# A change to a kernel

A Trainium2 kernel in raw Bass. Each change is traced through the code before it is run; then its result is given, and at the end why.

## The inputs

From the reference program:

~~~python
D_MODEL = 1024
BATCH = 1
SEQ = 256
DEPTH = 1
DEC_BATCH = 1
DEC_SEQ = 1024
PAST_LEN = 256
GRID_W = 64
EPS = 1e-6
D_HY = 512
HY_SHORT = 3
N_BANDS = 8
FILT_EMB = 1 + 2 * N_BANDS
FILT_HID = 64
DECAY_SLOW = -math.log(1e-2) / 1.5
DECAY_FAST = -math.log(1e-2) / 0.3
D_FN = 512
N_FN_GROUPS = 4
FN_GROUP = D_FN // N_FN_GROUPS
D_RG = 1024
N_RG_BLOCKS = 8
RG_BLOCK = D_RG // N_RG_BLOCKS
RG_CONV = 4
RG_C = 8.0
D_FF = -(-8 * D_MODEL // (3 * 256)) * 256
D_IN = 3 * D_HY + D_FN + 2 * D_RG + 3 * D_MODEL
SPLITS = (3 * D_HY, 3 * D_HY + D_FN, 3 * D_HY + D_FN + D_RG, 3 * D_HY + D_FN + 2 * D_RG)
kernel_name = 'hybrid_hyena_fnet_rglru_prefix_step'
_drawn_inputs = setup_inputs
def setup_inputs(seed: int = 0) -> dict:
    key = jax.random.key(seed)
    ks = iter(jax.random.split(key, 48))
    def nrm(shape, scale):
        return jax.random.normal(next(ks), shape, jnp.float32) * scale
    D = D_MODEL
    lam_u = jax.random.uniform(next(ks), (DEPTH, 2, D_RG), jnp.float32, 0.9, 0.999)
    return {
        'x_prompt': nrm((BATCH, SEQ, D), 1.0),
        'x_sample': nrm((DEC_BATCH, DEC_SEQ, D), 1.0),
        'c': nrm((DEC_BATCH, D), 1.0),
        'state_rglru': nrm((DEC_BATCH, DEPTH, 2, D_RG), 0.5),
        'c_ctx': nrm((D,), 1.0),
        'norm1_g': 1.0 + nrm((DEPTH, D), 0.02),
        'norm2_g': 1.0 + nrm((DEPTH, D), 0.02),
        'w_ada': nrm((DEPTH, D, 6 * D), 0.5 * D ** -0.5),
        'b_ada': nrm((DEPTH, 6 * D), 0.01),
        'w_in': nrm((DEPTH, D, D_IN), D ** -0.5),
        'hy_conv_w': nrm((DEPTH, HY_SHORT, 3 * D_HY), HY_SHORT ** -0.5),
        'hy_conv_b': nrm((DEPTH, 3 * D_HY), 0.01),
        'hy_f_w1': nrm((DEPTH, FILT_EMB, FILT_HID), FILT_EMB ** -0.5),
        'hy_f_b1': nrm((DEPTH, FILT_HID), 0.1),
        'hy_f_w2': nrm((DEPTH, FILT_HID, FILT_HID), FILT_HID ** -0.5),
        'hy_f_b2': nrm((DEPTH, FILT_HID), 0.1),
        'hy_f_w3': nrm((DEPTH, FILT_HID, 4 * D_HY), FILT_HID ** -0.5),
        'hy_f_freq': 1.0 + nrm((DEPTH, FILT_HID), 0.1),
        'hy_bias': nrm((DEPTH, 2, D_HY), 0.1),
        'w_a': nrm((DEPTH, D_HY, D), D_HY ** -0.5),
        'w_b': nrm((DEPTH, D_FN, D), D_FN ** -0.5),
        'rg_conv_w': nrm((DEPTH, RG_CONV, D_RG), RG_CONV ** -0.5),
        'rg_conv_b': nrm((DEPTH, D_RG), 0.01),
        'rg_wr': nrm((DEPTH, 2, N_RG_BLOCKS, RG_BLOCK, RG_BLOCK), RG_BLOCK ** -0.5),
        'rg_br': nrm((DEPTH, 2, D_RG), 0.01),
        'rg_wi': nrm((DEPTH, 2, N_RG_BLOCKS, RG_BLOCK, RG_BLOCK), RG_BLOCK ** -0.5),
        'rg_bi': nrm((DEPTH, 2, D_RG), 0.01),
        'rg_lam': jnp.log(lam_u) - jnp.log1p(-lam_u),
        'w_c': nrm((DEPTH, D_RG, D), D_RG ** -0.5),
        'w_o': nrm((DEPTH, D, D), D ** -0.5),
        'w_gu': nrm((DEPTH, D, 2 * D_FF), D ** -0.5),
        'w_down': nrm((DEPTH, D_FF, D), D_FF ** -0.5),
        'final_g': 1.0 + nrm((D,), 0.02),
    }
def setup_inputs(seed=0):
    import zlib
    import numpy as np
    out = dict(_drawn_inputs(seed))
    spreads = {}
    factors = {'state_rglru': 8.0,
     'norm1_g': 3.687,
     'norm2_g': 8.0,
     'rg_br': 29.325,
     'rg_bi': 26.166,
     'final_g': 7.554,
     'rg_conv_b': 6.258}
    for name, (base, spread) in spreads.items():
        noise = np.random.default_rng([zlib.crc32(name.encode()), seed]).standard_normal(out[name].shape)
        drawn = base * np.exp(spread * noise) if base else spread * noise
        out[name] = __import__('jax').numpy.asarray(drawn.astype(out[name].dtype))
    for name, factor in factors.items():
        out[name] = (out[name] * factor).astype(out[name].dtype)
    return out
~~~

## The kernel

This version passes the check below. Parts that the changes do not touch are left out, as marked.

~~~python
import math
from contextlib import ExitStack
import numpy as np
import concourse.bass as bass
from concourse import mybir
F32 = mybir.dt.float32
F32R = mybir.dt.float32r
ALU = mybir.AluOpType
ACT = mybir.ActivationFunctionType
AX_X = mybir.AxisListType.X
P = 128
D = 1024
KD = D // P
LAT, CTX = 1024, 256
T = LAT + CTX
NL, NC = LAT // P, CTX // P
NT = NL + NC
PIECES = [(0, 512, 0), (512, 1024, 0), (1024, 1280, 1)]
SEQS = [(0, LAT, 0), (LAT, T, 1)]
D_HY = 512
CH = D_HY // P
# ... lines 22 to 36 left out
MIX_BANKS = 5
# ... lines 38 to 43 left out
R_CONV, R_CONVB, R_BR, R_BI, R_ST = 512, 516, 517, 519, 521
# ... lines 45 to 47 left out
L2_TILE0 = TILES_L1
# ... lines 49 to 139 left out
        for out, terms, first in ((w[i], terms_w, None), (x[i], terms_x, temp(12 + s))):
            sums.append((out, [(a, c) for a, c in terms if abs(c) > 1e-9], first))
    for k in range(4):
        for out, terms, first in sums:
# ... lines 144 to 155 left out
class Chain:
    def __init__(self, eng, sem):
        self.eng, self.sem, self.n = eng, sem, 0
# ... lines 159 to 167 left out
    def add(self, ins):
        ins.then_inc(self.sem, 1)
        self.n += 1
    def settle(self):
        if self.n:
            self.eng.wait_ge(self.sem, self.n)
    def restart(self):
        self.settle()
        if self.n:
            self.eng.sem_clear(self.sem)
        self.n = 0
# ... lines 179 to 181 left out
    def add(self, out, a, b):
        self.chain.loose(self.dve.tensor_tensor(out, a, b, ALU.add))
# ... lines 184 to 191 left out
class MixUnits:
# ... lines 193 to 196 left out
    def bank(self, j):
        return j % MIX_BANKS
    def nth(self, it, j):
        b = j % MIX_BANKS
        return it * self.uses(b) + (self.base[b] + j // MIX_BANKS)
    def after(self, passes):
        return [self.base[b] + passes * self.uses(b) for b in range(MIX_BANKS)]
def places(buf, width, first=0):
# ... lines 205 to 234 left out
def build_program(nc, dr):
    ctx = ExitStack()
    with ctx:
        def sem(name):
            return ctx.enter_context(nc.semaphore(name))
        def sb(stack, name, shape, dt=F32):
            return stack.enter_context(nc.sbuf_tensor(name, shape, dt))
# ... lines 242 to 244 left out
        st = ExitStack()
# ... lines 246 to 262 left out
        sp_w = sb(ctx, "sp_w", [P, 6, 2 * KD])
# ... lines 264 to 277 left out
        st = ExitStack()
# ... lines 279 to 281 left out
        rstd_ctx = x_sq[1][:, LAT:T]
# ... lines 283 to 290 left out
        st = ExitStack()
# ... lines 292 to 299 left out
        ss_k = sb(st, "ss_k", [P, 2, P])
        taps_sq_b = kstage[:, 0:2 * NT, :]
        st.close()
# ... lines 303 to 314 stand in the diff
        fn_ch = sb(st, "fn_ch", [P, 4, P])
        fn_t = sb(st, "fn_t", [P, NT, 2, P])
        fn_u = sb(st, "fn_u", [P, NT, P])
# ... lines 318 to 320 left out
        fn_y = fn_u[:, :, :].rearrange("p n c -> p (n c)")
        fn_tmp = fn_c[:, :, :, :].rearrange("p n d c -> p (n d) c")
        st = ExitStack()
# ... lines 324 to 341 left out
        st = ExitStack()
# ... lines 343 to 352 left out
        wo_first.append(sb(early, "wo_first1", [P, D], F32R))
# ... lines 354 to 362 left out
        st = ExitStack()
# ... lines 364 to 367 left out
        st = ExitStack()
        wf_hi = list(w_hi) + [sb(st, f"wf_hi{s}", [P, D], F32R) for s in range(2, 6)]
        wf_lo = list(w_lo) + [sb(st, f"wf_lo{s}", [P, D], F32R) for s in range(2, 6)]
        last = ExitStack()
# ... lines 372 to 386 left out
        rpack_in = [sem(f"rpack_in{s}") for s in range(2)]
        fn_const_in, fn_in, hy_const_in = sem("fn_const_in"), sem("fn_in"), sem("hy_const_in")
# ... lines 389 to 392 left out
        k_stored, zc_stored = sem("k_stored"), sem("zc_stored")
        zb_stored, za_stored, gate_stored = sem("zb_stored"), sem("za_stored"), sem("gate_stored")
# ... lines 395 to 399 left out
        mix_free = [sem(f"mix_free{b}") for b in range(MIX_BANKS)]
# ... lines 401 to 405 left out
        csilu_set = sem("csilu_set")
        arg_ready = sem("arg_ready")
        sin_ready = sem("sin_ready")
# ... lines 409 to 415 stand in the diff
        f_bias_set = sem("f_bias_set")
        u_ready, hi_ready, h_ready = sem("u_ready"), sem("hi_ready"), sem("h_ready")
        u_act = sem("u_act")
# ... lines 419 to 421 left out
        ss_ready = sem("ss_ready")
        fa_ready = sem("fa_ready")
        k_ready = sem("k_ready")
# ... lines 425 to 431 stand in the diff
        z_ready = sem("z_ready")
        zhi_ready, z_split = sem("zhi_ready"), sem("z_split")
# ... lines 434 to 446 left out
        FILT_UNIT = (0, 1, 2, 4, 5, 6)
        SQUARES_UNIT = 3
        ROW_UNIT = tuple(range(7, 7 + 2 * ROWS_FIRST, 2))
# ... lines 450 to 454 left out
        u2 = MixUnits(u1_last.after(1), 12 + 5 + 3 + 12)
        RG_UNIT, FN1_UNIT, FN2_UNIT = (0, 12 + 5 + 3), 12, 12 + 5
        u3 = MixUnits(u2.after(KD // 2), 2 * (3 + 6 + 5))
        out_base = u3.after(CH)
# ... lines 459 to 468 left out
        def raw_z(n):
# ... lines 470 to 473 left out
            slot, nth = n % 2, 1 if n < 2 else n // 2
            return zraw[slot], zraw_in[slot], 16 * nth, 0 if n < 2 else n - 1
        use0 = OUT_TILE0 + 1
        LAST_INVERSE = (u3.bank(14 + 13), u3.nth(CH - 1, 14 + 13) + 1)
# ... lines 478 to 486 left out
        def _(sp):
            def load_tile(t, slot):
                sp.dma_start(w_raw[slot][:], stream[t]).then_inc(raw_in[slot], 16)
            def load_ahead(t, slot):
                sp.wait_ge(split_done, t + 1)
                load_tile(t + 2, slot)
# ... lines 493 to 507 left out
            sp.wait_ge(ada_row_ready, 1)
            for g in range(2):
# ... lines 510 to 515 stand in the diff
                sp.dma_start(decay[:], dr["decay"][i]).then_inc(decay_in, 16)
            def l1_pass(i, last):
                load_ahead(2 * i, 0)
# ... lines 519 to 522 left out
                sp.dma_start(dr["hy_s"][2 * i], hout[0][:]).then_inc(hy_stored[0], 16)
                load_ahead(2 * i + 1, 1)
# ... lines 525 to 529 left out
                sp.dma_start(dr["hy_s"][2 * i + 1], hout[1][:]).then_inc(hy_stored[1], 16)
# ... lines 531 to 533 left out
            with sp.Fori(0, 7) as i:
                l1_pass(i, False)
            l1_pass(7, True)
            sp.wait_ge(mod_ready, ROWS_FIRST + 8)
            sp.wait_ge(k_stored, 16 * 9)
# ... lines 539 to 572 stand in the diff
                    sp.wait_ge(z_split, splits)
                sp.dma_start(buf[:], src).then_inc(loaded, 16)
            def load_side(n, src):
# ... lines 576 to 581 left out
            z_src = [dr["zb_s"][c] for c in range(4)] + [dr["zc_s"][n] for n in range(8)] + \
# ... lines 583 to 585 left out
            def l3_pass(c, last):
                t = 6 * c + L3_TILE0
                for order in range(2):
                    load_ahead(t + 3 * order, 3 * order % 2)
                    sp.wait_ge(z_ready, 2 * c + (order + 1))
                    sp.dma_start(x_b[:], dr["hy_s"][c + (4 + 4 * order)]).then_inc(xg_in, 16)
                    sp.dma_start(hy_k[:], dr["k_s"][c + 4 * order]).then_inc(k_in, 16)
                    if order == 1 and not last:
                        sp.dma_start(v_b[:], dr["hy_s"][c + 1]).then_inc(v_in, 16)
                    if order == 1 and last:
                        load_z(2, dr["zb_s"][2])
                        load_z(3, dr["zb_s"][3])
                    for g in range(3):
                        j = 3 * order + g
                        if g:
                            load_ahead(t + j, j % 2)
# ... lines 602 to 604 left out
                        if last and order == 1 and g == 1:
                            sp.wait_ge(y_ready, 4 * CH)
                            for n in range(2):
                                load_z(n, dr["zb_s"][n])
# ... lines 609 to 615 left out
            l3_pass(CH - 1, True)
            sp.wait_ge(za_stored, 16 * (1 + CH))
            sp.wait_ge(gate_stored, 16 * (1 + TILES_L3))
            for n in range(4, 12):
# ... lines 620 to 622 left out
                if n % 2:
                    load_ahead(OUT_TILE0 + (n - 5) // 2, (n - 5) // 2 % 2)
            for n in range(12, 16):
                load_z(n, z_src[n])
            for n in range(8):
                load_side(8 + n, gate_src[8 + n])
                load_ahead(OUT_TILE0 + 4 + n, n % 2)
            for n in range(8):
                load_side(16 + n, gate_src[16 + n])
                if n % 2:
                    load_ahead(OUT_TILE0 + 12 + n // 2, n // 2 % 2)
            for m in range(KD):
                sp.wait_ge(m_split, m + 1)
                sp.dma_start(x1[:, m, :], dr["x"][m]).then_inc(x_loaded[m], 16)
                load_ahead(OUT_TILE0 + 16 + m, m % 2)
            sp.dma_start(ident_end[:], dr["ident"]).then_inc(ident_again, 16)
            with sp.Fori(0, FFN_STEPS * FFN_TILES // 2 - 1) as m:
                load_ahead(2 * m + MIX_TILES, 0)
                load_ahead(2 * m + (MIX_TILES + 1), 1)
# ... lines 642 to 649 left out
        def _(pool):
            nc.gpsimd.memset(csilu[:, :, 2:QUAD], 0.0).then_inc(csilu_set, 1)
            nc.gpsimd.memset(ones[:], 1.0).then_inc(consts_set, 1)
            nc.gpsimd.memset(eps[:], EPS).then_inc(consts_set, 1)
# ... lines 654 to 659 stand in the diff
                nc.gpsimd.tensor_tensor(hi[:], w_raw[slot % 2][:], zero_col[:].to_broadcast([P, D]),
                                        ALU.add).then_inc(pool_step, 1)
                pool.wait_ge(pool_step, t + 1)
# ... lines 663 to 666 left out
            with pool.Fori(1, OUT_TILE0 // 2 + 1) as m:
# ... lines 668 to 683 left out
            with pool.Fori(1, FFN_STEPS) as s:
# ... lines 685 to 690 left out
        def _(pe):
            mm = nc.tensor.matmul
            def split_product(out, w_pair, x_pair, first, last):
                mm(out, w_pair[0], x_pair[0], start=first, stop=False)
# ... lines 695 to 711 left out
            def mix_unit(units, it, j):
                b = units.bank(j)
                pe.wait_ge(mix_free[b], units.nth(it, j))
                return mix(b), mix_done[b]
            def ada_row_unit(units, it, j, slots, loads):
                out, done = mix_unit(units, it, j)
                for n, slot in enumerate(slots):
                    pe.wait_ge(ada_in[slot], loads)
# ... lines 720 to 770 left out
            def taps_units(units, it, j0, loads):
                pe.wait_ge(w3_in, loads)
# ... lines 773 to 825 left out
            def fnet_tokens(c):
                for j in range(5):
                    pe.wait_ge(mix_free[u2.bank(FN1_UNIT + j)], u2.nth(c, FN1_UNIT + j) + 1)
# ... lines 829 to 835 left out
            with pe.Fori(0, KD // 2) as m:
                for s in range(2):
# ... lines 838 to 842 left out
                    pe.wait_ge(xr_ready, n + 2)
                    pe.wait_ge(rpack_in[s], 16 * m + 16)
# ... lines 845 to 894 left out
            def branch_product(other, nth, ws, xs, cols):
                bank0, done, free = (3, other_done, other_free) if other else (0, proj_done, proj_free)
                for b, (a, e, _) in enumerate(PIECES):
                    pe.wait_ge(free[b], nth if other else nth + use0)
# ... lines 899 to 915 left out
            for b in range(3):
                pe.wait_ge(mix_free[b], out_base[b])
# ... lines 918 to 924 left out
            def norm2_sum(p):
# ... lines 926 to 929 left out
                pe.wait_ge(mix_free[b], out_base[b])
# ... lines 931 to 953 left out
            pe.wait_ge(mix_free[4], out_base[4])
# ... lines 955 to 1033 left out
        def _(act):
            own = Chain(act, act_step)
            fn = nc.scalar.activation
            def take_mix(units, it, j):
                b = units.bank(j)
                act.wait_ge(mix_done[b], units.nth(it, j) + 1)
                return mix(b), mix_free[b]
            def mix_taken(units, it, j):
                act.wait_ge(mix_free[units.bank(j)], units.nth(it, j) + 1)
# ... lines 1043 to 1047 left out
            def take_filter(layer):
# ... lines 1049 to 1052 left out
                for j, (a, e, _) in enumerate(PIECES):
                    src, free = take_mix(u_setup, 0, FILT_UNIT[3 * layer + j])
                    fn(arg[0:rows, a:e], src[0:rows, 0:e - a], ACT.Identity, bias=f_bias[0:rows, layer:layer + 1],
                       scale=f_vec[0:rows, 2:3]).then_inc(free, 1)
            for k in range(KD):
                act.wait_ge(x_loaded[k], 16)
                if k >= 3:
                    act.wait_ge(x_sq_summed, k - 2)
                fn((x_sq[k % 2] if k else x_sq_sum)[:], x_in[:, k, :], ACT.Square).then_inc(sq_ready, 1)
                if k == 1:
# ... lines 1063 to 1071 stand in the diff
            take_filter(1)
            act.wait_ge(consts_set, 3)
            for r in range(ROWS_FIRST):
                src, free = take_mix(u_setup, 0, ROW_UNIT[r])
                act.wait_ge(mod_ready, r)
                own(fn(ada_row[:, :], src[:, :], ACT.Copy))
                act.sem_inc(free, 1)
                act.sem_inc(ada_row_ready, 1)
                if r == 0:
                    src, free = take_mix(u_setup, 0, SQUARES_UNIT)
                    own(fn(rstd_col[:, :], src[:, 0:2 * NT], ACT.Sqrt, bias=eps[:, 0:1], scale=1.0 / D))
                    act.sem_inc(free, 1)
                    act.sem_inc(rms_ready, 1)
# ... lines 1085 to 1087 left out
            def round_normed(p, u_at, shift_chunk, made, rounded):
                a, e, seq = PIECES[p]
                for k in range(KD):
                    act.wait_ge(made, KD * p + k + 1)
                    fn(h_hi[:, k, a:e], u_at(k, a, e), ACT.Identity,
                       bias=mod[:, shift_chunk + k, seq:seq + 1]).then_inc(rounded, 1)
# ... lines 1094 to 1096 left out
            for p, (a, e, seq) in enumerate(PIECES):
                for k in range(KD):
                    n = KD * p + k
                    if U_BY_ACT[n]:
                        if n >= 2:
                            act.wait_ge(h_ready, n - 1)
                        fn(u_t[n % 2][:, 0:e - a], x_in[:, k, a:e], ACT.Identity, bias=mod[:, k, seq:seq + 1],
                           scale=norm_a[:, k, seq:seq + 1]).then_inc(u_act, 1)
                    if p < 2:
                        fn(h_hi[:, k, a:e], x_in[:, k, a:e], ACT.Identity, bias=mod[:, k, seq:seq + 1],
                           scale=norm_a[:, k, seq:seq + 1]).then_inc(hi_ready, 1)
                    else:
                        act.wait_ge(u_ready, u_made(n, False))
                        fn(h_hi[:, k, a:e], u_t[n % 2][:, 0:e - a], ACT.Identity,
                           bias=mod[:, k, seq:seq + 1]).then_inc(hi_ready, 1)
# ... lines 1112 to 1122 left out
            def into_padded(use, dst):
                for b, (a, e, seq) in enumerate(PIECES):
                    src, free = take_proj(use, b)
                    at = PAD_CTX if seq else PAD_LAT + a
                    fn(dst[:, at:at + e - a], src[:, 0:e - a], ACT.Copy).then_inc(free, 1)
# ... lines 1128 to 1131 left out
            def take_k(units, it, unit, j, imag):
                src, free = take_mix(units, it, unit)
                base = FH * imag + 4 * j
                fn(kstage[:, base:base + 4, :].rearrange("p a c -> p (a c)"), src, ACT.Copy).then_inc(free, 1)
            def l1_pass(i, units, it, last):
                conv_base(2 * i, 0)
                src, free = take_mix(units, it, 0)
                act.wait_ge(mod_ready, i + ROWS_FIRST)
                own(fn(ada_row[:, :], src[:, :], ACT.Copy))
                act.sem_inc(free, 1)
                act.sem_inc(ada_row_ready, 1)
# ... lines 1143 to 1146 left out
                src, free = take_mix(units, it, 4)
                fn(k_root[:, bass.ds(i, 1), :], src[:, 0:4].unsqueeze(1), ACT.Sqrt, bias=eps[:, 0:1]).then_inc(free, 1)
# ... lines 1149 to 1152 left out
                act.sem_inc(k_ready, 1)
                if not last:
                    taps_squares(i + 1)
                own.restart()
            taps_squares(0)
            with act.Fori(0, 7) as i:
# ... lines 1159 to 1162 left out
            def take_fnet_channels(c):
                for j in range(5):
                    src, free = take_mix(u2, c, FN1_UNIT + j)
                    fn(fn_c[:, 2 * j:2 * j + 2, :, :].rearrange("p a b c -> p (a b c)"), src[:, 0:512],
                       ACT.Copy).then_inc(free, 1)
            def take_fnet_tokens(c):
                for j in range(3):
                    src, free = take_mix(u2, c, FN2_UNIT + j)
                    if j < 2:
                        dst = fn_y[:, 0:LAT].rearrange("p (f k) -> p k f", k=NL)[:, 4 * j:4 * j + 4, :]
                        src = src[:, 0:512].rearrange("p (k f) -> p k f", k=4)
                    else:
                        for q in range(2):
                            mix_taken(u2, c, FN2_UNIT + q)
                        dst = fn_y[:, LAT:T].rearrange("p (f k) -> p k f", k=NC)
                        src = src[:, 0:256].rearrange("p (k f) -> p k f", k=2)
                    fn(dst, src, ACT.Copy).then_inc(free, 1)
            with act.Fori(0, KD // 2) as m:
                for s in range(2):
                    n = 2 * m + s
                    act.wait_ge(xr_ready, n + 1)
# ... lines 1184 to 1199 stand in the diff
                           bias=rpack[s][:, bias:bias + 1]).then_inc(free, 1)
# ... lines 1201 to 1206 stand in the diff
                        fn(r_b[d][:], a_b[d][:], ACT.Square).then_inc(a2_ready, 1)
                    for d in range(2):
                        act.wait_ge(m2_ready, 2 * n + (d + 1))
                        fn(r_b[d][:], r_b[d][:], ACT.Sqrt).then_inc(root_ready, 1)
                    if s == 0:
                        take_fnet_channels(m)
                    own.restart()
# ... lines 1214 to 1218 left out
            def l3_pass(c, last):
                for order in range(2):
                    j0 = 14 * order
                    def gate(g, pieces=(0, 1, 2)):
                        n = 3 * order + g
                        act.wait_ge(gate_stored, 96 * c + 16 * (n + 1))
                        for b in pieces:
                            a, e, _ = PIECES[b]
                            src, free = take_proj(6 * c + (L3_TILE0 + 1 + n), b)
                            fn(g_st[:, a:e], src[:, 0:e - a], ACT.Sigmoid).then_inc(free, 1)
                    if order == 0:
                        act.wait_ge(xr_ready, 1 + KD)
# ... lines 1231 to 1233 left out
                    for j in range(3):
                        src, free = take_mix(u3, c, j0 + j)
                        w = min(4, NT - 4 * j)
                        fn(ztok[:, 4 * j:4 * j + w, :].rearrange("p a c -> p (a c)"), src[:, 0:w * P],
                           ACT.Copy).then_inc(free, 1)
                    gate(1, (0, 1))
                    for j in range(6):
                        at = BLOCKS[j // 2][1]
                        src, free = take_mix(u3, c, j0 + 3 + j)
                        part = hy_z[:, FH:2 * FH, :] if j % 2 else hy_z[:, 0:FH, :]
                        fn(part[:, at, :], src[:].rearrange("p (a c) -> p a c", a=4), ACT.Copy).then_inc(free, 1)
                    gate(1, (2,))
                    src, free = take_mix(u3, c, j0 + 9)
                    fn(hy_y[:, 16:20, :].rearrange("p a c -> p (a c)"), src[:], ACT.Copy).then_inc(free, 1)
                    by_pair = hy_y[:, :, :].rearrange("p (f b) c -> p f (b c)", b=2)
                    for j, pair in enumerate(PAIRS):
# ... lines 1250 to 1254 left out
                        src, free = take_mix(u3, c, j0 + 10 + j)
                        fn(by_pair[:, at:at + 3:2, :], src[:].rearrange("p (a x) -> p a x", a=2),
                           ACT.Copy).then_inc(free, 1)
# ... lines 1258 to 1277 left out
            def norm2_root(p):
# ... lines 1279 to 1281 left out
                fn(mix(b)[:, 0:e - a], mix(b)[:, 0:e - a], ACT.Sqrt, bias=eps[:, 0:1],
                   scale=1.0 / D).then_inc(mix_free[b], 1)
            def norm2_round(p, k):
                a, e, seq = PIECES[p]
                act.wait_ge(u2_ready, KD * p + k + 1)
                fn(h_hi[:, k, a:e], norm2_u(k, a, e), ACT.Identity,
                   bias=mod[:, 3 * KD + k, seq:seq + 1]).then_inc(h2_hi, 1)
# ... lines 1289 to 1385 left out
        def _(dve):
            own = Chain(dve, dve_step)
            bf = Butterfly(dve, own)
            tt, ts, stt = nc.vector.tensor_tensor, nc.vector.tensor_scalar, nc.vector.scalar_tensor_tensor
            def take_mix(units, it, j):
                b = units.bank(j)
                dve.wait_ge(mix_done[b], units.nth(it, j) + 1)
                return mix(b), mix_free[b]
            def mix_taken(units, it, j):
                dve.wait_ge(mix_free[units.bank(j)], units.nth(it, j) + 1)
            def proj_taken(use):
                for b in range(3):
                    dve.wait_ge(proj_free[b], use + 1)
            dve.wait_ge(filt_in, 32)
            ts(f_bias[:, :], f_vec[:, 0:2], f_vec[:, 2:3], None, ALU.mult).then_inc(f_bias_set, 1)
            def sum_square(k):
# ... lines 1402 to 1404 left out
                tt(x_sq_sum[:], x_sq_sum[:], x_sq[k % 2][:], ALU.add).then_inc(x_sq_summed, 1)
# ... lines 1406 to 1415 left out
            def softplus(part):
                w = [sp_w[:, n, :] for n in range(6)]
                if part == 0:
                    dve.wait_ge(vec_in, 16)
                    lam = vec[:, V_LAM:V_LAM + 16]
                    own(ts(w[0], lam, -1.0, None, ALU.mult))
                    own(tt(w[1], lam, w[0], ALU.min))
# ... lines 1423 to 1429 stand in the diff
                    own(ts(sp_pos[:], w[5], 0.0, None, ALU.is_equal))
# ... lines 1431 to 1437 stand in the diff
                    own(tt(w[4], w[4], w[0], ALU.add))
                    own(ts(sp_pos[:], w[4], RG_C, None, ALU.mult))
                    own(ts(sp_neg[:], w[4], -RG_C, None, ALU.mult))
# ... lines 1441 to 1452 left out
            tt(rstd_diag[:, :, :], ident[:, :].unsqueeze(1).to_broadcast([P, NT, P]),
               rstd_col[:, :].rearrange("p (t s) -> p t s", s=2)[:, :, 0:1].to_broadcast([P, NT, P]),
               ALU.mult).then_inc(diag_ready, 1)
            def ada_add(units, it, j, group, n):
                src, free = take_mix(units, it, j)
                tt(mod[:, bass.ds(2 * group, n), :], src[:, 0:2 * n].rearrange("p (a b) -> p a b", a=n),
                   vec[:, bass.ds(2 * group + V_BADA, n)].unsqueeze(2).to_broadcast([P, n, 2]),
                   ALU.add).then_inc(free, 1)
                dve.wait_ge(free, units.nth(it, j) + 1)
                dve.sem_inc(mod_ready, 1)
            dve.wait_ge(vec_in, 16)
            for r in range(ROWS_FIRST):
                ada_add(u_setup, 0, TURN_UNIT[r], 2 * r, 4)
                if r in (1, 2):
# ... lines 1467 to 1469 left out
                    for k in range(KD):
                        dve.wait_ge(x_loaded[k], 16)
                        own.add(tt(x_in[:, k, a:e], x_in[:, k, a:e], ps[p], ALU.mult))
                    own.settle()
                    dve.sem_inc(proj_free[p], 1)
# ... lines 1475 to 1478 left out
            def norm_piece(p, x, root, u_at, shift_chunk, made, rounded, ready):
                a, e, seq = PIECES[p]
# ... lines 1481 to 1491 left out
            dve.sem_inc(norm_ready, 1)
            for p, (a, e, seq) in enumerate(PIECES):
                for k in range(KD + 1):
                    n = KD * p + k
                    if k < KD:
                        if n >= 2:
                            dve.wait_ge(h_ready, n - 1)
                        if p < 2 and not U_BY_ACT[n]:
                            ts(u_t[n % 2][:, 0:e - a], x_in[:, k, a:e], norm_a[:, k, seq:seq + 1],
                               mod[:, k, seq:seq + 1], ALU.mult, ALU.add).then_inc(u_ready, 1)
# ... lines 1502 to 1520 left out
            def conv_sides(tile, s):
# ... lines 1522 to 1531 left out
                for b in range(3):
                    dve.sem_inc(proj_free[b], 1)
                dve.sem_inc(hy_conved, 1)
            def depthwise(out, src, taps_at, bias, count, left, last_sem):
                for a, e, seq in SEQS:
                    at = (PAD_CTX if seq else PAD_LAT) - left
                    own.add(ts(out[:, a:e], src[:, at:at + e - a], taps_at(0), bias, ALU.mult, ALU.add))
                own.settle()
                for k in range(1, count):
                    for a, e, seq in SEQS:
                        at = (PAD_CTX if seq else PAD_LAT) - left + k
                        own.add(stt(out[:, a:e], src[:, at:at + e - a], taps_at(k), out[:, a:e],
                                    ALU.mult, ALU.add))
                    own.settle()
                dve.sem_inc(last_sem, 1)
# ... lines 1547 to 1552 left out
            def make_taps(units, it, j0, loads):
                dve.wait_ge(decay_in, loads)
                for j in range(5):
                    src, free = take_mix(units, it, j0 + j)
# ... lines 1557 to 1562 left out
                    ins.then_inc(free, 1)
# ... lines 1564 to 1567 left out
                dve.sem_inc(taps_ready, 1)
            def l1_pass(i, units, it, last):
# ... lines 1570 to 1572 left out
                for j in range(3):
                    dve.wait_ge(mix_done[units.bank(1 + j)], units.nth(it, 1 + j) + 1)
                first_stage(tsum, f_a, f_t)
                dve.sem_inc(fa_ready, 1)
# ... lines 1577 to 1581 left out
                own.restart()
            def sum_squares(i):
                dve.wait_ge(taps_sq, i + 1)
                sq = taps_sq_b
                own.loose(tt(sq[:, 0:8, :], sq[:, 0:8, :], sq[:, 8:16, :], ALU.add))
                own.loose(tt(sq[:, 16:18, :], sq[:, 16:18, :], sq[:, 18:20, :], ALU.add))
                own.loose(tt(sq[:, 0:4, :], sq[:, 0:4, :], sq[:, 4:8, :], ALU.add))
                own.loose(tt(ss_k[:, 1, :], sq[:, 16, :], sq[:, 17, :], ALU.add))
                own(tt(sq[:, 0:2, :], sq[:, 0:2, :], sq[:, 2:4, :], ALU.add))
                own(tt(ss_k[:, 0, :], sq[:, 0, :], sq[:, 1, :], ALU.add))
                dve.sem_inc(ss_ready, 1)
            def even_stage():
                own(tt(tsum[:, :, :], taps[:, :, 0, :], taps[:, :, 1, :], ALU.add))
                first_stage(tsum, f_a, f_t)
                dve.sem_inc(fa_ready, 1)
            make_taps(u_taps, 0, 0, 16)
            even_stage()
            own.restart()
            with dve.Fori(0, 7) as i:
                l1_pass(i, u1, i, False)
            l1_pass(7, u1_last, 0, True)
            for a, e in ((0, PAD_LAT), (PAD_LAT + LAT, PAD_CTX), (PAD_CTX + CTX, PAD_T)):
                own(nc.vector.memset(rin[:, a:e], 0.0))
            dve.sem_inc(rin_zero, 1)
            mix_taken(u1_last, 0, 4)
            roots = k_root[:, :, :]
            own(tt(k_bias[:].rearrange("p (n s) -> p n s", s=4), roots,
                   vec[:, V_HB:V_HB + 8].unsqueeze(2).to_broadcast([P, 8, 4]), ALU.mult))
            own(nc.vector.reciprocal(k_scale[:], roots.rearrange("p n s -> p (n s)")))
            own.restart()
            def fnet_first_stage(c):
                dve.wait_ge(fn_in, 16 * c + 16)
                out = spectrum_places(fn_a)
                real_dft_even(bf, places(fn_u, P), places(fn_tmp, P), out)
                bf.add(fn_a[:, 9, :], fn_u[:, NL, :], fn_u[:, NL + 1, :])
# ... lines 1617 to 1632 stand in the diff
                        own.add(tt(i_b[d][:], i_b[d][:], xr[:], ALU.mult))
                        dve.wait_ge(a2_ready, 2 * n + (d + 1))
# ... lines 1635 to 1658 stand in the diff
                    dve.wait_ge(z_split, at)
                dve.wait_ge(zhi_ready, at + 1)
                if 4 <= n < 12:
# ... lines 1662 to 1664 left out
                tt(lo, raw_z(n)[0][:], hi.bitcast(F32), ALU.subtract).then_inc(z_split, 1)
            def l3_pass(c, last):
                for order in range(2):
# ... lines 1668 to 1674 left out
                    own.settle()
                    dve.sem_inc(hya_ready, 1)
                    real_dft_odd(bf, places(ztok, P), places(hy_y, P), spectrum)
                    own.settle()
                    dve.sem_inc(hya_ready, 1)
                    dve.wait_ge(k_in, 32 * c + 16 * (order + 1))
                    for n, (_, at) in enumerate(BLOCKS):
# ... lines 1682 to 1686 left out
                        own.add(tt(ii, im, k_im, ALU.mult))
                        own.add(tt(ir, im, k_re, ALU.mult))
                        own(tt(rr, re, k_re, ALU.mult))
                        own.add(tt(im, re, k_im, ALU.mult))
                        own.settle()
                        own.add(tt(re, rr, ii, ALU.subtract))
                        own.add(tt(im, im, ir, ALU.add))
                        own.settle()
                        if n:
                            dve.sem_inc(y_ready, 1)
# ... lines 1697 to 1720 left out
                    dve.sem_inc(z_ready, 1)
# ... lines 1722 to 1725 left out
            def take_branch(job, m):
# ... lines 1727 to 1732 left out
                if job >= 8:
                    for b in range(3):
                        dve.wait_ge(*branch_free(job, b))
                    tt(x1[:, m, :], x1[:, m, :], side[job % 2][:], ALU.add).then_inc(side_used, 1)
            def split_merged(m):
                dve.wait_ge(mhi_ready, m + 1)
                tt(h_lo[:, m, :], x1[:, m, :], h_hi[:, m, :].bitcast(F32), ALU.subtract).then_inc(m_split, 1)
# ... lines 1740 to 1757 left out
            def add_square(p, i):
# ... lines 1759 to 1762 left out
                tt(sq_sum[:, a:e], sq_sum[:, a:e], sq_o[:, a:e], ALU.add).then_inc(sq_summed, 1)
            def norm2_root(p):
                a, e, _ = PIECES[p]
                b = NORM_BANKS[p]
                dve.wait_ge(mix_free[b], out_base[b] + 1)
                own(nc.vector.reciprocal(mix(b)[:, 0:e - a], mix(b)[:, 0:e - a]))
            def norm2_part(p, k):
                a, e, seq = PIECES[p]
# ... lines 1771 to 1813 left out
            def add_square_end(p, k):
# ... lines 1815 to 1818 left out
                tt(sq_end_sum[p], sq_end_sum[p], sq_end[k % 2][:, 0:e - a], ALU.add).then_inc(sq3_summed, 1)
            def add_down(s, p, m, last=False):
                a, e, seq = PIECES[p]
# ... lines 1822 to 1931 left out
def kernel(x_prompt, x_sample, c, state_rglru, c_ctx, norm1_g, norm2_g, w_ada, b_ada, w_in,
# ... lines 1933 to 1966 left out
    rpack = np.concatenate([mats, vectors], axis=2)
# ... lines 1968 to 1991 left out
    dr = {k: nc.dram_tensor(f"in_{k}", v.shape, F32, kind="ExternalInput").ap() for k, v in arrays.items()}
    for name, shape in (("y", (P, KD, T)), ("state_out", (P, KD, 2))):
        dr[name] = nc.dram_tensor(f"out_{name}", shape, F32, kind="ExternalOutput").ap()
    for name, shape in SCRATCH:
        dr[name] = nc.dram_tensor(f"scratch_{name}", shape, F32).ap()
# ... lines 1997 to 2001 left out
~~~

## The check

Each version is built for the chip and then run in the instruction-level simulator with its race detector on. The run must end, and the outputs must be finite and agree with the reference within bounds. A version can fail by a data race, a semaphore race, a deadlock, NaN or inf, wrong values, a read of memory that it has not written, or a refusal by the build. The simulator fills memory that was never written with NaN and refuses most reads of bytes that still belong to an earlier tile. The race detector takes semaphore waits and drains, with what follows from them, as order. Queue order serves between TensorE's matmuls and transposes, except in the row-tile case below; on another engine it does not order a compute instruction's write after an earlier compute instruction's read, whatever the distance. It also counts as data races, when nothing orders them, two engines on one PSUM bank and 32-partition quadrant, reads included; two matmuls from different row tiles of one tiling mode into one bank and quadrant; and two Pool instructions in which different Q7 cores both read or both write the same 16 partitions, the cores being counted from each operand's start partition. A wait on an engine's compute instruction covers its earlier compute instructions. Most reads of SBUF or PSUM bytes last written under another tensor's name are refused, padding included.

## Change 1, to the kernel above

~~~diff
--- before.py
+++ after.py
@@ -303,12 +303,13 @@
         st = ExitStack()
         r_b, i_b, a_b = ([sb(st, f"{name}0", [P, T])] for name in ("r_b", "i_b", "a_b"))
         rin = sb(st, "rin", [P, PAD_T])
-        g_ry = sb(st, "g_ry", [P, T])
+        g_ry = [sb(st, "g_ry0", [P, T])]
         xr = sb(st, "xr", [P, T])
         rpack = [sb(st, f"rpack{s}", [P, R_ALL]) for s in range(2)]
         for buf, name in ((r_b, "r_b"), (i_b, "i_b"), (a_b, "a_b")):
             buf.append(sb(st, f"{name}1", [P, T]))
         t_b = [sb(st, f"t_b{d}", [P, T]) for d in range(2)]
+        g_ry.append(sb(st, "g_ry1", [P, T]))
         st.close()
         fwd_stack.close()
         st = ExitStack()
@@ -409,7 +410,7 @@
         ada_row_ready = sem("ada_row_ready")
         mod_ready = sem("mod_ready")
         sp_ready = sem("sp_ready")
-        sp_e, sp_l = sem("sp_e"), sem("sp_l")
+        sp_act = sem("sp_act")
         sq_ready = sem("sq_ready")
         x_sq_summed = sem("x_sq_summed")
         rms_ready, diag_ready, norm_ready = sem("rms_ready"), sem("diag_ready"), sem("norm_ready")
@@ -425,7 +426,7 @@
         xr_ready, xr_used = sem("xr_ready"), sem("xr_used")
         a2_ready = sem("a2_ready")
         m2_ready, root_ready = sem("m2_ready"), sem("root_ready")
-        zc_ready = sem("zc_ready")
+        zc_ready, scanned = sem("zc_ready"), sem("scanned")
         fna_ready = sem("fna_ready")
         hya_ready = sem("hya_ready")
         y_ready = sem("y_ready")
@@ -510,6 +511,7 @@
                 sp.dma_start(ada_w[g][:], dr["w_ada"][ADA_FIRST + g]).then_inc(ada_in[g], 16)
             for stored in (k_stored, za_stored, zb_stored, zc_stored, gate_stored, hy_stored[0], hy_stored[1]):
                 sp.sem_inc(stored, 16)
+            sp.sem_inc(zc_stored, 16)
             sp.wait_ge(h_ready, 3 * KD)
             def load_taps(i):
                 sp.dma_start(w3[:], dr["w3"][i]).then_inc(w3_in, 16)
@@ -539,34 +541,36 @@
             sp.dma_start(rpack[0][:], dr["rpack"][0]).then_inc(rpack_in[0], 16)
             sp.dma_start(fn_ch[:], dr["fn_ch"]).then_inc(fn_const_in, 16)
             sp.dma_start(fn_t[:], dr["fn_t"]).then_inc(fn_const_in, 16)
-            def l2_pair(m, last):
-                sp.wait_ge(zb_stored, 16 * m + 16)
-                sp.dma_start(fn_u[:], dr["hy_s"][m + 12]).then_inc(fn_in, 16)
-                for s in range(2):
-                    n = 2 * m + s
-                    if not (last and s):
-                        sp.wait_ge(zc_ready, n + 1)
-                        sp.dma_start(rpack[1 - s][:], dr["rpack"][n + 1]).then_inc(rpack_in[1 - s], 16)
-                    load_ahead(2 * n + L2_TILE0, 0)
-                    load_ahead(2 * n + (L2_TILE0 + 1), 1)
-                    if s == 1:
-                        sp.wait_ge(mix_free[u2.bank(FN2_UNIT + 2)], u2.nth(m, FN2_UNIT + 2) + 1)
-                        sp.dma_start(dr["zb_s"][m], fn_y).then_inc(zb_stored, 16)
-                    if last and s:
-                        sp.wait_ge(zb_stored, 16 * (1 + CH))
+            def l2_chunk(n):
+                m, s = n // 2, n % 2
+                load_ahead(2 * n + L2_TILE0, 0)
+                load_ahead(2 * n + (L2_TILE0 + 1), 1)
+                if s:
+                    sp.wait_ge(mix_free[u2.bank(FN2_UNIT + 2)], u2.nth(m, FN2_UNIT + 2) + 1)
+                    sp.dma_start(dr["zb_s"][m], fn_y).then_inc(zb_stored, 16)
+                    sp.wait_ge(zb_stored, 16 * m + 32)
+                    if n < KD - 1:
+                        sp.dma_start(fn_u[:], dr["hy_s"][m + 13]).then_inc(fn_in, 16)
+                    else:
                         sp.dma_start(ident3[:], dr["ident"]).then_inc(hy_const_in, 16)
                         sp.dma_start(fwd3[:], dr["fwd"]).then_inc(hy_const_in, 16)
                         sp.dma_start(inv[:], dr["inv"]).then_inc(hy_const_in, 16)
                         sp.dma_start(v_b[:], dr["hy_s"][0]).then_inc(v_in, 16)
-                    sp.wait_ge(zc_ready, n + 2)
-                    sp.dma_start(dr["zc_s"][n], r_b[0][:]).then_inc(zc_stored, 16)
+                if n:
+                    sp.wait_ge(zc_ready, n + 1)
+                if n < KD - 1:
+                    sp.dma_start(rpack[1 - s][:], dr["rpack"][n + 1]).then_inc(rpack_in[1 - s], 16)
+                if n:
+                    sp.dma_start(dr["zc_s"][n - 1], g_ry[1 - s][:]).then_inc(zc_stored, 16)
             for s in range(2):
                 sp.wait_ge(hy_stored[s], 16 * (1 + TILES_L1 // 2))
-            with sp.Fori(0, KD // 2 - 1) as m:
-                l2_pair(m, False)
-            l2_pair(KD // 2 - 1, True)
+            sp.dma_start(fn_u[:], dr["hy_s"][12]).then_inc(fn_in, 16)
+            for n in range(KD):
+                l2_chunk(n)
+            sp.wait_ge(zc_ready, KD + 1)
+            sp.dma_start(dr["zc_s"][KD - 1], g_ry[1][:]).then_inc(zc_stored, 16)
             sp.dma_start(dr["state_out"], fin[:]).then_inc(fin_stored, 16)
-            sp.wait_ge(zc_stored, 16 * (1 + KD))
+            sp.wait_ge(zc_stored, 16 * (2 + KD))
             def load_z(n, src):
                 buf, loaded, _, splits = raw_z(n)
                 if splits:
@@ -654,6 +658,7 @@
             nc.gpsimd.memset(zero_col[:], 0.0).then_inc(consts_set, 1)
             for ready in [hy_conved, xr_ready, zc_ready, z_ready] + f_free:
                 pool.sem_inc(ready, 1)
+            pool.sem_inc(scanned, 2)
             pool.wait_ge(consts_set, 3)
             def split(t, slot, hi, lo):
                 pool.wait_ge(raw_in[slot % 2], t * 8 + (16 - 8 * (slot % 2)))
@@ -1063,9 +1068,9 @@
                     take_filter(0)
                 if k == 3:
                     act.wait_ge(sp_ready, 1)
-                    fn(sp_w[:, 2, :], sp_w[:, 1, :], ACT.Exp).then_inc(sp_e, 1)
+                    fn(sp_w[:, 2, :], sp_w[:, 1, :], ACT.Exp).then_inc(sp_act, 1)
                     act.wait_ge(sp_ready, 2)
-                    fn(sp_w[:, 4, :], sp_w[:, 3, :], ACT.Ln).then_inc(sp_l, 1)
+                    fn(sp_w[:, 4, :], sp_w[:, 3, :], ACT.Ln).then_inc(sp_act, 1)
                 if k == KD - 3:
                     act.wait_ge(arg_ready, 1)
                     fn(h1f[:, :], arg[0:FILT_HID, :], ACT.Sin).then_inc(sin_ready, 1)
@@ -1184,16 +1189,17 @@
                     into_padded(2 * n + (L2_TILE0 + 1), rin)
                     if s == 1:
                         take_fnet_tokens(m)
-                    act.wait_ge(zc_ready, n + 1)
+                    act.wait_ge(zc_stored, 16 * n + 16)
                     for b, (a, e, _) in enumerate(PIECES):
                         src, free = take_proj(2 * n + (L2_TILE0 + 2), b)
-                        fn(g_ry[:, a:e], src[:, 0:e - a], ACT.Gelu_apprx_tanh).then_inc(free, 1)
-                    act.wait_ge(zc_stored, 16 * n + 16)
+                        fn(g_ry[s][:, a:e], src[:, 0:e - a], ACT.Gelu_apprx_tanh).then_inc(free, 1)
                     for q in range(2):
                         act.wait_ge(hy_stored[q], 16 * (1 + TILES_L1 // 2))
                     for j in range(12):
                         d, which = j // 6, j // 3 % 2
                         a, e, _ = PIECES[j % 3]
+                        if j % 6 == 0:
+                            act.wait_ge(scanned, 2 * n + (d + 1))
                         src, free = take_mix(u2, m, RG_UNIT[s] + j)
                         bias = (R_BR, R_BI)[which] + d
                         fn((r_b, i_b)[which][d][:, a:e], src[:, 0:e - a], ACT.Sigmoid,
@@ -1201,6 +1207,8 @@
                     for d in range(2):
                         for j in range(3):
                             mix_taken(u2, m, RG_UNIT[s] + 6 * d + j)
+                        if d == 0:
+                            act.wait_ge(zc_ready, n + 1)
                         own.add(fn(a_b[d][:], r_b[d][:], ACT.Exp, scale=sp_neg[:, bass.ds(2 * n + d, 1)]))
                         own.add(fn(t_b[d][:], r_b[d][:], ACT.Tanh, scale=sp_pos[:, bass.ds(2 * n + d, 1)]))
                         own.settle()
@@ -1423,7 +1431,7 @@
                     own(ts(w[0], w[0], 0.0, None, ALU.max))
                     dve.sem_inc(sp_ready, 1)
                 if part == 1:
-                    dve.wait_ge(sp_e, 1)
+                    dve.wait_ge(sp_act, 1)
                     own(ts(w[3], w[2], 1.0, None, ALU.add))
                     dve.sem_inc(sp_ready, 1)
                     own(ts(w[5], w[3], 1.0, None, ALU.subtract))
@@ -1431,7 +1439,7 @@
                     own(tt(w[5], w[5], sp_pos[:], ALU.add))
                     own(nc.vector.reciprocal(w[5], w[5]))
                 if part == 2:
-                    dve.wait_ge(sp_l, 1)
+                    dve.wait_ge(sp_act, 2)
                     own(tt(w[4], w[4], sp_pos[:], ALU.add))
                     own(tt(w[4], w[4], w[5], ALU.mult))
                     own(tt(w[4], w[4], w[2], ALU.mult))
@@ -1617,16 +1625,28 @@
                 bf.sub(fn_a[:, 10, :], fn_u[:, NL, :], fn_u[:, NL + 1, :])
                 own.settle()
                 dve.sem_inc(fna_ready, 1)
-            with dve.Fori(0, KD // 2) as m:
+            def conv_chunk(n, s, loads):
+                proj_taken(2 * n + (L2_TILE0 + 1))
+                dve.wait_ge(rpack_in[s], loads)
+                depthwise(xr, rin, lambda k: rpack[s][:, R_CONV + k:R_CONV + k + 1],
+                          rpack[s][:, R_CONVB:R_CONVB + 1], 4, 2, xr_ready)
+            def scan_part(n, s, d):
+                dve.wait_ge(root_ready, 2 * n + (d + 1))
+                first = LAT if d == 0 else T - 1
+                own(nc.vector.memset(r_b[d][:, first:first + 1], 1.0))
+                own(tt(i_b[d][:], r_b[d][:], i_b[d][:], ALU.mult))
+                for a, e, seq in SEQS:
+                    step = slice(a, e) if d == 0 else (slice(e - 1, a - 1, -1) if a else slice(e - 1, None, -1))
+                    start = 0.0 if seq else rpack[s][:, R_ST + d:R_ST + d + 1]
+                    own.add(nc.vector.tensor_tensor_scan(t_b[d][:, step], a_b[d][:, step], i_b[d][:, step],
+                                                         start, ALU.mult, ALU.add))
+                own.settle()
+                dve.sem_inc(scanned, 1)
+            def l2_pair(m, last):
                 for s in range(2):
                     n = 2 * m + s
-                    proj_taken(2 * n + (L2_TILE0 + 1))
-                    dve.wait_ge(rpack_in[s], 16 * m + 16)
-                    pack = rpack[s]
-                    depthwise(xr, rin, lambda k: pack[:, R_CONV + k:R_CONV + k + 1],
-                              pack[:, R_CONVB:R_CONVB + 1], 4, 2, xr_ready)
-                    if s == 0:
-                        fnet_first_stage(m)
+                    if s and not last:
+                        fnet_first_stage(m + 1)
                     for d in range(2):
                         for j in range(3):
                             mix_taken(u2, m, RG_UNIT[s] + 6 * d + 3 + j)
@@ -1635,24 +1655,24 @@
                         stt(r_b[d][:], r_b[d][:], 1.0, t_b[d][:], ALU.add, ALU.mult).then_inc(m2_ready, 1)
                     own.settle()
                     dve.sem_inc(xr_used, 1)
-                    for d in range(2):
-                        dve.wait_ge(root_ready, 2 * n + (d + 1))
-                        first = LAT if d == 0 else T - 1
-                        own(nc.vector.memset(r_b[d][:, first:first + 1], 1.0))
-                        own(tt(i_b[d][:], r_b[d][:], i_b[d][:], ALU.mult))
-                        for a, e, seq in SEQS:
-                            step = slice(a, e) if d == 0 else (slice(e - 1, a - 1, -1) if a else slice(e - 1, None, -1))
-                            start = 0.0 if seq else pack[:, R_ST + d:R_ST + d + 1]
-                            own.add(nc.vector.tensor_tensor_scan(t_b[d][:, step], a_b[d][:, step], i_b[d][:, step],
-                                                                 start, ALU.mult, ALU.add))
-                    own.settle()
+                    scan_part(n, s, 0)
+                    if not (last and s):
+                        conv_chunk(n + 1, 1 - s, 16 * m + 16 * (s + 1))
+                    scan_part(n, s, 1)
                     own.add(nc.vector.tensor_copy(fin[:, bass.ds(n, 1), 0], t_b[0][:, T - 1:T]))
                     own.add(nc.vector.tensor_copy(fin[:, bass.ds(n, 1), 1], t_b[1][:, LAT:LAT + 1]))
-                    own(tt(r_b[0][:], t_b[0][:], t_b[1][:], ALU.add))
+                    own.settle()
+                    own(tt(t_b[0][:], t_b[0][:], t_b[1][:], ALU.add))
                     proj_taken(2 * n + (L2_TILE0 + 2))
-                    own(tt(r_b[0][:], r_b[0][:], g_ry[:], ALU.mult))
+                    own(tt(g_ry[s][:], t_b[0][:], g_ry[s][:], ALU.mult))
                     dve.sem_inc(zc_ready, 1)
                     own.restart()
+            conv_chunk(0, 0, 16)
+            fnet_first_stage(0)
+            own.restart()
+            with dve.Fori(0, KD // 2 - 1) as m:
+                l2_pair(m, False)
+            l2_pair(KD // 2 - 1, True)
             def split_z(n):
                 at = Z_ORDER.index(n)
                 if n == 3:
~~~

### Trace

1. The diff, hunk by hunk.
   - Allocation: `g_ry` becomes `g_ry0`, `g_ry1`, each [P, T] fp32 (5120 B per partition).
   - Semaphores: `sp_e`, `sp_l` become `sp_act`; `scanned` is new.
   - SP prologue: `zc_stored` gets another 16.
   - SP level 2: `l2_pair` in a loop becomes `l2_chunk(n)` unrolled. It reorders the `fn_u`, `rpack` and `zb_s` traffic, and `zc_s[n - 1]` is stored from `g_ry[1 - s]`. The last wait becomes `16 * (2 + KD)`.
   - Pool: `scanned` starts at 2.
   - ACT: Exp and Ln increment `sp_act`; Gelu goes to `g_ry[s]` after `zc_stored`; `scanned` waits precede the sigmoids and a `zc_ready` wait precedes Exp/Tanh.
   - DVE: softplus waits on `sp_act`; conv of chunk n+1 and the Fourier stage of pair m+1 are hoisted; the sum goes to `t_b[0]` and the product to `g_ry[s]`.

2. Does merging `sp_e` and `sp_l` let Ln's increment meet the wait for Exp? ACT runs Exp, then `act.wait_ge(sp_ready, 2)`, then Ln. DVE makes `sp_ready` 2 only after `dve.wait_ge(sp_act, 1)`. Value 1 therefore comes from Exp alone and value 2 from Ln. That closes it.

3. `scanned` starts at 2 and gains two per chunk. ACT waits `2 * n + (d + 1)` at j = 0 and 6. For n=0 these are 1 and 2, met by Pool. For n=1 they are 3 and 4: chunk 0's scans of d=0 and d=1. For n=7 they are 15 and 16, scans of chunk 6. Each scan part ends with `own.settle()` before `dve.sem_inc(scanned, 1)`, so `r_b[d]`, `i_b[d]` and `a_b[d]` are free before the sigmoids. No DVE increment can precede the n=0 waits, because scanning needs `root_ready`, later on ACT.

4. Is `t_b` overwritten while DVE still adds or copies it? Before Exp/Tanh at d=0 ACT waits `zc_ready, n + 1`. It starts at 1 and rises once per chunk, so at n=3 the value 4 means chunks 0 to 2 are complete. DVE settles the `fin` copies before the in-place add into `t_b[0]`. Closed by those lines.

5. Hoisted convolution. In chunk n, DVE waits on the taken RG units and settles the use of `xr` before `conv_chunk(n + 1, ...)` writes it. The PE reads are finished, since their banks were taken. For m=0, s=0 the slot is 1 with loads 16; for s=1 it is slot 0 with 32; for m=3, s=0 it is slot 1 with 64. These match one load of slot 0 in the prologue and alternation afterwards. `rin` is refilled behind `act.wait_ge(xr_ready, n + 1)`. The last conv leaves `xr_ready` at 9, agreeing with ACT's later `1 + KD`.

6. Does the hoist close a cycle? Chunk n+1's `rin` needs ACT past the roots of chunk n. DVE made both `m2_ready` increments before `scan_part(n, s, 0)`, so ACT can finish both roots. For s=0, ACT also takes Fourier channels m, whose first stage is already done. ACT then reaches `into_padded` of n+1 before its next `scanned` or `zc_ready` wait. No cycle shows in the printed lines.

7. Fourier data: `fn_u` for pair m+1 is loaded after `sp.wait_ge(zb_stored, 16 * m + 32)`. Initially 16, after store m it is 16m+32, so `fn_y` has left. DVE waits `fn_in` 16(m+1)+16 for m+1, five values below the limit, the last being 64 for pair 3; four loads exist. The token units were taken before that load, so the PE reads of `fn_c` are over before `fn_tmp` reuses it.
   Correction: the waits are 16, 32, 48 and 64, four values, one per load.

8. `rpack[1 - s]` is reloaded after `zc_ready >= n + 1`, when chunk n-1 (that slot's user) has ended. For n=0 slot 1 is first filled, without that wait, and nobody has used it. This also holds at n=6, which loads pack 7 into slot 1.

9. Output stores: parity first. Chunk n=1 stores `zc_s[0]` from `g_ry[0]`; chunk 2 stores `zc_s[1]` from `g_ry[1]`; the tail stores `zc_s[7]` from `g_ry[1]`. Indices are right. The semaphore begins at 32, and eight stores bring it to 160 = 16*(2+8), the final wait.

10. ACT reuses `g_ry[s]` after `act.wait_ge(zc_stored, 16 * n + 16)`. At n=0 it is 16 and at n=1 it is 32, both from the SP prologue. At n=2 it is 48: store 0 is meant. At n=7 it is 128: stores 0 to 5 are meant. Can store n-1 contribute to that count while store n-2 is still in flight?
    SP issues store 0 in `l2_chunk(1)` after `zc_ready >= 2`, and store 1 in `l2_chunk(2)` after `zc_ready >= 3`. Between them SP waits only on `mix_free`, `zb_stored`, `split_done` and `zc_ready`; none names `zc_stored`.

11. Does another engine order them? `zc_ready` = 3 needs DVE chunk 1 complete. That needs chunk 1's Gelu, whose ACT wait was 32, met before store 0. It also needs ACT's `into_padded` for chunk 2, which stands before the wait for 48. The `split_done` waits of `l2_chunk(2)` concern weight tiles; the tile they need depends at most on earlier projection uses, not on ACT passing the wait for 48. So store 1 may be issued with store 0 unfinished and before ACT passes that wait. The old code, waiting for store n-1 before the chunk's output could be formed, kept one store in flight.

12. The consequence: both stores increment one semaphore, 16 engine completions each. The Trainium skill's "DMA: Bandwidth & Descriptors" says completion is not FIFO per issuing engine, and that with two DMAs in flight on one semaphore, the later one's early completions can fill the earlier one's count. The wait for 48 can be met by a mix of stores 0 and 1. Gelu of chunk 2 would then write `g_ry[0]` while store 0 still reads it. The same holds at n=4 and n=6. Elsewhere alternate slots have their own semaphores, as with `rpack_in` and `hy_stored`; this new double buffer does not.

13. The space of `g_ry1` cannot be summed, since surrounding allocations are left out; growth is 5 KiB. The scan operands are unchanged in kind, and the new products are fp32 SBUF operations legal on DVE.

14. Ranking: the arithmetic, counts and new DVE order hold. The fault met first is the ambiguous wait on `zc_stored`, starting at n=2, present in the ordering whatever the timing. A possible data race on `g_ry[s]` follows from it. The forecast is a semaphore race.

Verdict before the run: it fails with a semaphore race (chance of passing: 13 in 100).

### Result

The version failed with a semaphore race.

~~~text
SemaphoreRace: SP (I-207) increments semaphore 142:zc_stored from 48 to 64 and is not ordered after Activation (I-5884)'s wait for it >= 48, which can be met by SP (I-200) (incremented it to 48) and also by this update: on hardware the wait may pass after either.
~~~

## Trying a fix

Steps 10 to 12 found it: I-200 is store 0 (to 48), I-207 store 1 (to 64), I-5884 the chunk 2 wait. Each store must follow its predecessor's completion. Waits on SP supply that in `l2_chunk` and the tail, keeping both `g_ry` slots and all counts.

~~~diff
--- before.py
+++ after.py
@@ -562,4 +562,5 @@
                     sp.dma_start(rpack[1 - s][:], dr["rpack"][n + 1]).then_inc(rpack_in[1 - s], 16)
                 if n:
+                    sp.wait_ge(zc_stored, 16 * n + 16)
                     sp.dma_start(dr["zc_s"][n - 1], g_ry[1 - s][:]).then_inc(zc_stored, 16)
             for s in range(2):
@@ -569,4 +570,5 @@
                 l2_chunk(n)
             sp.wait_ge(zc_ready, KD + 1)
+            sp.wait_ge(zc_stored, 16 * KD + 16)
             sp.dma_start(dr["zc_s"][KD - 1], g_ry[1][:]).then_inc(zc_stored, 16)
             sp.dma_start(dr["state_out"], fin[:]).then_inc(fin_stored, 16)
~~~

Before store n-1 the count is 32 + 16 * (n-1) = 16n + 16, so the new waits are 32 at n=1, 48 at n=2 and 144 in the tail. Each names only earlier stores, so no cycle can arise, and every later increment follows those that ACT counted. The final 160 stands. The remaining risk is a second fault hidden behind this one, likely where `g_ry1` or the level 3 buffers share space; that risk is moderate. Chance of passing: 82 in 100.

The patched version passed the check.

The run confirms that the two waits remove the race and hid no second fault; the patched version was not run on a chip. The patch cures the fault and gives up having two `zc_s` stores in flight. "Each store must follow its predecessor's completion" is too strict as a rule of order, since a semaphore per slot would also do, if the kernel had one more free. "Each names only earlier stores" is false at n=1, where 32 comes from SP's prologue alone.

## Why change 1 failed

The rule comes from the message: a later increment must not be able to meet a wait that stands for an earlier one. It is safe when ordered after that wait, or after the increments that the wait counted. Before the change, ACT held the sigmoids of chunk n until store n-1 was complete, so store n could not be issued early.

A chip is exposed too: the Gelu could overwrite `g_ry[0]` while it is still being read. This was not run on a chip.

The trace in hindsight. The forecast was right, by the true cause. Steps 10 to 12 decided it, with step 10 asking whether a later store can fill the count and step 12 naming the mixed completions. One false detail is in step 10: "Between them SP waits only on `mix_free`, `zb_stored`, `split_done` and `zc_ready`". Between stores 0 and 1, in `l2_chunk(2)`, s is 0, so only `split_done` (inside `load_ahead`) and `zc_ready` apply. The conclusion stands. Step 11's claim about what the weight tiles depend on rested on left-out lines; the message settles it, since it finds store 1's increment unordered after ACT's wait. The patched version's pass settles, for this check, the doubts about `scanned`, the hoisted convolution, the `fn_u` loads and the space for `g_ry1`.

To carry over. When a stored buffer is doubled but its completion semaphore stays single, check whether the issuing queue can start store n before store n-1 has fully counted and before the waiter for that earlier count has passed.
